# A change to a kernel

A Trainium2 kernel in Tile. Each change is traced through the code before it is run; then its result is given, and at the end why.

## The inputs

From the reference program:

~~~python
D_MODEL = 1024
BATCH = 1
SEQ = 1024
DEPTH = 1
N_Q_HEADS = 8
N_KV_HEADS = 2
HEAD_DIM = 64
ATTN_WIDTH = N_Q_HEADS * HEAD_DIM
KV_WIDTH = N_KV_HEADS * HEAD_DIM
WINDOW = 128
BLOCK = 128
ROPE_THETA = 500000.0
ROPE_DIM = HEAD_DIM // 4
CONV_WIDTH = D_MODEL - ATTN_WIDTH
CONV_GROUPS = 8
CONV_WIDTH_K = 31
MIX_WIDTH = ATTN_WIDTH + CONV_WIDTH
IN_WIDTH = ATTN_WIDTH + 2 * KV_WIDTH + 2 * CONV_WIDTH
PEER_HEADS = 8
N_KEYS = 128
N_EXPERTS = N_KEYS * N_KEYS
PEER_QUERY_DIM = 256
PEER_HALF = PEER_QUERY_DIM // 2
PEER_TOPK = 16
PEER_CHUNK = 128
PLE_DIM = 256
DEEPNORM_ALPHA = (2 * DEPTH) ** 0.25
DEEPNORM_BETA = (8 * DEPTH) ** -0.25
LN_EPS = 1e-5
NEG_INF = -1e30
kernel_name = "hymba_conv_swa_sink_peer_deepnorm_ple"
_drawn_inputs = setup_inputs
def setup_inputs(seed: int = 0) -> dict:
    key = jax.random.key(seed)
    ks = jax.random.split(key, 24)
    f32 = jnp.float32
    nrm = lambda k, shape, scale: jax.random.normal(k, shape, f32) * scale
    x = jax.random.normal(ks[0], (BATCH, SEQ, D_MODEL), f32)
    p = jax.random.normal(ks[1], (DEPTH, BATCH, SEQ, PLE_DIM), f32)
    offsets = jax.random.randint(ks[2], (BATCH,), 0, 1024, dtype=jnp.int32)
    positions = (offsets[:, None] + jnp.arange(SEQ, dtype=jnp.int32)[None, :]).astype(jnp.int32)
    return {
        "x": x,
        "p": p,
        "positions": positions,
        "w_in": nrm(ks[3], (DEPTH, D_MODEL, IN_WIDTH), D_MODEL ** -0.5),
        "sinks": nrm(ks[4], (DEPTH, N_Q_HEADS), 0.5),
        "conv_w": nrm(ks[5], (DEPTH, CONV_WIDTH_K, CONV_WIDTH), CONV_WIDTH_K ** -0.5),
        "conv_b": nrm(ks[6], (DEPTH, CONV_WIDTH), 0.01),
        "conv_ln_g": 1.0 + nrm(ks[7], (DEPTH, CONV_WIDTH), 0.02),
        "conv_ln_b": nrm(ks[8], (DEPTH, CONV_WIDTH), 0.01),
        "w_out": nrm(ks[9], (DEPTH, MIX_WIDTH, D_MODEL), DEEPNORM_BETA * MIX_WIDTH ** -0.5),
        "ln1_g": 1.0 + nrm(ks[10], (DEPTH, D_MODEL), 0.02),
        "ln1_b": nrm(ks[11], (DEPTH, D_MODEL), 0.01),
        "peer_query": nrm(ks[12], (DEPTH, D_MODEL, PEER_HEADS * PEER_QUERY_DIM), D_MODEL ** -0.5),
        "peer_keys": nrm(ks[13], (DEPTH, PEER_HEADS, 2, N_KEYS, PEER_HALF), PEER_HALF ** -0.5),
        "peer_u": nrm(ks[14], (DEPTH, N_EXPERTS, D_MODEL), D_MODEL ** -0.5),
        "peer_v": nrm(ks[15], (DEPTH, N_EXPERTS, D_MODEL), DEEPNORM_BETA * PEER_HEADS ** -0.5),
        "ple_proj": nrm(ks[16], (DEPTH, PLE_DIM, D_MODEL), DEEPNORM_BETA * PLE_DIM ** -0.5),
        "ple_gate": nrm(ks[17], (DEPTH, D_MODEL, D_MODEL), D_MODEL ** -0.5),
        "ln2_g": 1.0 + nrm(ks[18], (DEPTH, D_MODEL), 0.02),
        "ln2_b": nrm(ks[19], (DEPTH, D_MODEL), 0.01),
    }
def setup_inputs(seed=0):
    import zlib
    import numpy as np
    out = dict(_drawn_inputs(seed))
    spreads = {}
    factors = {'sinks': 200.0,
     'conv_b': 7.847,
     'conv_ln_g': 18.649,
     'conv_ln_b': 93.215,
     'ln1_b': 4.152,
     'ln2_g': 24.713,
     'ln2_b': 48.14}
    for name, (base, spread) in spreads.items():
        noise = np.random.default_rng([zlib.crc32(name.encode()), seed]).standard_normal(out[name].shape)
        drawn = base * np.exp(spread * noise) if base else spread * noise
        out[name] = __import__('jax').numpy.asarray(drawn.astype(out[name].dtype))
    for name, factor in factors.items():
        out[name] = (out[name] * factor).astype(out[name].dtype)
    return out
~~~

## The kernel

This version passes the check below.

~~~python
import contextlib
import numpy as np
import concourse.bass as bass
import concourse.tile as tile
from concourse import mybir
from concourse.masks import make_identity
F32 = mybir.dt.float32
F32R = mybir.dt.float32r
BF = mybir.dt.bfloat16
I32 = mybir.dt.int32
U32 = mybir.dt.uint32
AF = mybir.ActivationFunctionType
OP = mybir.AluOpType
AX = mybir.AxisListType
PSUM = bass.MemoryType.PSUM
DRAM = bass.MemoryType.DRAM
P = 128
T = 1024
NT = T // P
D = 1024
KD = D // P
ALPHA = float(2.0 ** 0.25)
EPS = 1e-5
TAPS = 31
HALO = TAPS - 1
ROWS = [16, 8, 5, 4, 3, 2, 2, 2, 1, 1, 1, 1, 1, 1, 1, 1]
STARTS = [int(v) for v in np.concatenate([[0], np.cumsum(ROWS)[:-1]])]
NC = sum(ROWS)
LOW = -3.0e38
NA = 3
ND = (NT - NA) * P
GA, GB = list(range(NA)), list(range(NA, NT))
TB = 32
GPAD = 1024
SB = 16
UB = 7
ROWLAG = 3
LAG = 2
AHEAD = 3
SPILL = 80
SET, RING = 3, 7
GG = 2
PAGES, WPAGES, RAWS, GEB, OB = 5, 6, 3, 3, 3
ORDER = "x0:3|k:1|c0:5|t0:1|c0:1|t0:1|c0:2|x1:4|q0:3|x1:1|q0:1|t0:1|q0:2|t0:1|c1:2|t0:2|c1:1|t1:2|t0:1|a0:1|t0:1|c1:1|t0:1|a0:1|c1:1|t0:1|q1:1|t0:1|a0:1|t1:2|t0:4|q1:2|a0:4|t1:3|a0:1|l0:1|t1:1|l0:1|q1:3|c1:1|l0:1|c1:1|t0:1|l0:1|t1:1|a1:1|c1:1|l0:1|t1:1|w0:1|a1:1|t1:1|w0:1|a1:2|t1:1|a1:1|w0:1|t1:2|a1:1|t1:1|w0:3|a1:1|w0:1|a1:1|t1:1|w0:1|a1:1|n0:1|a1:3|n0:1|l1:4|n0:1|y:1|l1:2|y:2|l1:2|y:3|w1:2|l1:1|w1:6|y:1|n1:1|y:1|n1:1|y:2|n1:1|y:2|n1:1|y:1|n1:1|y:3|u:1|h:4|u:1|h:3|u:1|h:5|u:1|h:1|u:1|h:1|u:1|h:1|u:1|h:1|u:1|h:1|u:1|h:1|u:1|h:1|u:4|h:5|g:1"
UA, UQ, UC, UF = 14, 9, 14, 3
RQ, RC, RG, RU = 105, 5, 160, 180
TIE = 4
RX = 2
ZC = 3
TC = dict(schedule_with_timeline_sim=True)
def two_pi_parts():
    parts, rest = [], 2.0 * np.pi
    for step in (2.0 ** -2, 2.0 ** -5, 2.0 ** -15, 2.0 ** -22):
        c = np.floor(rest / step) * step
        parts.append(float(c))
        rest -= c
    parts.append(float(np.float32(rest)))
    return parts
def n_split(n):
    k = -(-n // 512)
    while n % k or (n // k) % 2:
        k += 1
    return [(i * (n // k), n // k) for i in range(k)]
def run(gen):
    for _ in gen:
        pass
def chain(*gens):
    for g in gens:
        yield from g
def weave(*streams):
    live = [[g, n, 0] for g, n in streams if n]
    while live:
        s = min(live, key=lambda v: (v[2] + 0.5) / v[1])
        if s[2] == s[1] or next(s[0], 0) == 0:
            live.remove(s)
        s[2] += 1
def layer(tc, io):
    nc = tc.nc
    out = io["out"]
    w_in, w_out, w_q = io["w_in"][0], io["w_out"][0], io["peer_query"][0]
    x_d, u_d, v_d = io["x"][0], io["peer_u"][0], io["peer_v"][0]
    groups = [GA, GB]
    stack = contextlib.ExitStack()
    C = stack.enter_context(tc.tile_pool(name="const", bufs=1))
    DR = stack.enter_context(tc.tile_pool(name="dram", bufs=1, space=DRAM))
    X = stack.enter_context(tc.tile_pool(name="resid", bufs=1))
    opened = []
    def pool(name, side):
        p = tc.tile_pool(name=name, bufs=1, side=side, reuse_waits="tile")
        opened.append(p)
        return p, p.__enter__()
    def close(p):
        opened.remove(p)
        p.__exit__(None, None, None)
    x1_dr = DR.tile([NA * P, D], F32, name="x1_dr")
    r_dr = DR.tile([NA * P, D], F32, name="r_dr")
    g_dr = DR.tile([ND // TB, P, P * TB + GPAD], F32, name="g_dr")
    e_dr = DR.tile([P, P, ND], F32, name="e_dr")
    def banks(name):
        p = tc.tile_pool(name=name, bufs=2, space=PSUM, reuse_waits="tile")
        opened.append(p)
        return p, p.__enter__()
    PP_p, PP = banks("psum")
    def pt():
        return PP.tile([P, 512], F32, name="pt")
    def behind(ins, marks, n):
        if n and len(marks) >= n:
            tc.add_manual_dep(ins.ins, marks[-n].ins.name,
                              mybir.DependencyInfo(mybir.DependencyClass.NoSync, mybir.DependencyReason.DATA),
                              reason="order of the streams")
    def ph():
        return PP.tile([P, 512], F32, name="ph", bufs=4)
    def pv():
        return PP.tile([P, 512], F32, name="pv")
    def sub(eng, o, a, b):
        return eng.tensor_tensor(o, a, b, op=OP.subtract)
    def split(hi, lo, src, eng):
        nc.scalar.copy(hi, src)
        return sub(eng, lo, src, hi.bitcast(F32))
    def mm3(ps, lh, ll, rh, rl, first, last):
        nc.tensor.matmul(ps, lh, rh, start=first, stop=False)
        nc.tensor.matmul(ps, lh, rl, start=False, stop=False)
        nc.tensor.matmul(ps, ll, rh, start=False, stop=last)
    ident = C.tile([P, P], F32, name="ident")
    make_identity(nc, ident)
    minus = C.tile([P, P], F32R, name="minus")
    nc.scalar.activation(minus, ident, AF.Copy, scale=-1.0)
    iota_b = C.tile([P, P], BF, name="iota_b")
    gat = {i: C.tile([P, P], F32, name=f"gat{i}") for i in range(NT)}
    ids = {i: C.tile([P, P], I32, name=f"ids{i}") for i in GA}
    i1b = {i: C.tile([P, P], BF, name=f"i1b{i}") for i in GB}
    i2b = {i: C.tile([P, P], BF, name=f"i2b{i}") for i in GB}
    acc = {i: X.tile([P, D], F32, name=f"acc{i}") for i in GB}
    AB_p, AB_ = pool("front_b", "right")
    act = [None, tuple(AB_.tile([P, KD, ND], F32R, name=f"act{c}") for c in "hl")]
    AF_p, AF_ = pool("front_a", "left")
    act[0] = tuple(AF_.tile([P, KD, NA * P], F32R, name=f"acta{c}") for c in "hl")
    work = {i: acc[i] if i in acc else AF_.tile([P, D], F32, name=f"work{i}") for i in range(NT)}
    PG_p, PG = pool("pages", "right")
    WP_p, WP = pool("wpages", "right")
    def page(shape, dt, name):
        return PG.tile(shape, dt, name=name, tag="page", bufs=PAGES)
    def wpage(shape, dt, name):
        return WP.tile(shape, dt, name=name, tag="wpage", bufs=WPAGES)
    def kv(shape, name):
        return WP.tile(shape, F32, name=name, tag="kv", bufs=3)
    def bcast(src, name, pool_=None):
        t = page([P, src.shape[0]], F32, name) if pool_ is None else pool_.tile([P, src.shape[0]], F32, name=name)
        nc.sync.dma_start(t, src.partition_broadcast(P))
        return t
    W, W_ = pool("front", "right")
    stack.enter_context(tc.manual_schedule(engines={mybir.EngineType.Pool}))
    iot = page([P, P], I32, "iot")
    nc.gpsimd.iota(iot, pattern=[[1, P]], base=0, channel_multiplier=0)
    nc.vector.tensor_copy(iota_b, iot)
    mask = W_.tile([P, 2 * P], BF, name="mask")
    nc.gpsimd.memset(mask, 0.0)
    nc.gpsimd.affine_select(out=mask[:, :P], in_=mask[:, :P], compare_op=OP.is_gt, fill=-1e30, base=0,
                            pattern=[[1, P]], channel_multiplier=-1)
    nc.gpsimd.affine_select(out=mask[:, P:], in_=mask[:, P:], compare_op=OP.is_ge, fill=-1e30, base=0,
                            pattern=[[-1, P]], channel_multiplier=1)
    ones = W_.tile([P, P], F32, name="ones")
    nc.gpsimd.memset(ones, 1.0 / 512.0)
    halo = W_.tile([P, 4, HALO], F32, name="halo")
    nc.gpsimd.memset(halo, 0.0)
    kT, vt = {}, {}
    chan = W_.tile([P, 3, 4], F32, name="chan")
    cw = W_.tile([P, 4, TAPS], F32, name="cw")
    sink = bcast(io["sinks"][0], "sink", W_)
    trig = W_.tile([P, 2, NT, 8], F32, name="trig")
    def constants():
        for j, n in enumerate(("conv_b", "conv_ln_g", "conv_ln_b")):
            nc.sync.dma_start(chan[:, j, :], io[n][0].rearrange("(b p) -> p b", p=P))
        cw_raw = page([TAPS, 512], F32, "cw_raw")
        nc.sync.dma_start(cw_raw, io["conv_w"][0])
        ps = pt()
        for b in range(4):
            nc.tensor.transpose(ps[:, b * 32:b * 32 + TAPS], cw_raw[:, b * P:(b + 1) * P], ident[:TAPS, :TAPS])
        nc.scalar.copy(cw, ps[:, :128].rearrange("p (b k) -> p b k", b=4)[:, :, :TAPS])
        pos_i = W_.tile([P, NT], I32, name="pos_i")
        nc.sync.dma_start(pos_i, io["positions"][0].rearrange("(n p) -> p n", p=P))
        pos_f = W_.tile([P, NT], F32, name="pos_f")
        nc.vector.tensor_copy(pos_f, pos_i)
        freq = W_.tile([P, 8], F32, name="freq")
        inv = np.float32(500000.0) ** (-np.arange(8, dtype=np.float32) * np.float32(2.0 / 16))
        for j in range(8):
            nc.gpsimd.memset(freq[:, j:j + 1], float(np.float32(inv[j])))
        ang = W_.tile([P, NT, 8], F32, name="ang")
        nc.vector.tensor_tensor(ang, pos_f[:, :, None].to_broadcast([P, NT, 8]),
                                freq[:, None, :].to_broadcast([P, NT, 8]), op=OP.mult)
        magic = float(1.5 * 2 ** 23)
        for j, (quarter, shift) in enumerate(((0.25, float(np.pi / 2)), (0.0, 0.0))):
            k_t = W_.tile([P, NT, 8], F32, name="k_t")
            nc.vector.tensor_scalar(k_t, ang, float(1.0 / (2.0 * np.pi)), quarter, op0=OP.mult, op1=OP.add)
            nc.vector.tensor_scalar(k_t, k_t, magic, None, op0=OP.add)
            nc.vector.tensor_scalar(k_t, k_t, magic, None, op0=OP.subtract)
            r_t = trig[:, j]
            src = ang
            for c in two_pi_parts():
                nc.vector.scalar_tensor_tensor(r_t, k_t, -c, src, op0=OP.mult, op1=OP.add)
                src = r_t
            if shift:
                nc.vector.tensor_scalar(r_t, r_t, shift, None, op0=OP.add)
            nc.vector.tensor_scalar(r_t, r_t, 3.1415925, -3.1415925, op0=OP.min, op1=OP.max)
        nc.scalar.activation(trig, trig, AF.Sin)
    def transposes(dst, j, src):
        sl = slice(j * P, (j + 1) * P)
        for h in range(0, KD, 4):
            ps = pt()
            for k in range(4):
                nc.tensor.transpose(ps[:, k * P:(k + 1) * P], src[:, (h + k) * P:(h + k + 1) * P], ident)
            split(dst[0][:, h:h + 4, sl], dst[1][:, h:h + 4, sl], ps.rearrange("p (k t) -> p k t", k=4), nc.vector)
    def w_split(src, k, n):
        raw = wpage([P, k, n], F32, "wraw")
        nc.sync.dma_start(raw, src.rearrange("(k p) n -> p k n", p=P))
        hi = wpage([P, k, n], F32R, "wh")
        lo = wpage([P, k, n], F32R, "wl")
        split(hi, lo, raw, nc.vector)
        return hi, lo
    def by_token(gi, src, c0, cn, sink_fn):
        g, (aH, aL) = groups[gi], act[gi]
        pss = [(ph() if j < 4 else pv())[:, :cn] for j in range(len(g))]
        kn = D // cn
        for kq in range(KD // kn):
            wh, wl = w_split(src[P * kn * kq:P * kn * (kq + 1), c0:c0 + cn], kn, cn)
            for j in range(len(g)):
                sl = slice(j * P, (j + 1) * P)
                for k in range(kn):
                    kk = kn * kq + k
                    mm3(pss[j], aH[:, kk, sl], aL[:, kk, sl], wh[:, k, :], wl[:, k, :], kk == 0, kk == KD - 1)
                if kk == KD - 1:
                    sink_fn(g[j], pss[j])
            yield
    def by_channel(gi, src, c0, sink_fn):
        aH, aL = act[gi]
        wh, wl = w_split(src[:, c0:c0 + P], KD, P)
        for (t0, tn) in n_split(len(groups[gi]) * P):
            ps = ph()[:, :tn]
            for k in range(KD):
                mm3(ps, wh[:, k, :], wl[:, k, :], aH[:, k, t0:t0 + tn], aL[:, k, t0:t0 + tn], k == 0, k == KD - 1)
            sink_fn(ps, t0, tn)
    def s_x(gi):
        for j, i in enumerate(groups[gi]):
            xt = page([P, D], F32, "xt")
            nc.sync.dma_start(xt, x_d[i * P:(i + 1) * P, :])
            transposes(act[gi], j, xt)
            yield
    def s_qkv(gi):
        def put_q(i, ps):
            nc.scalar.copy(work[i][:, :512], ps)
        def put_kv(i, ps):
            nc.scalar.copy(
                work[i][:, 512:768].rearrange("p (g u d) -> p g u d", g=2, u=2),
                ps[:, :P].rearrange("p (g d) -> p g d", g=2)[:, :, None, :].to_broadcast([P, 2, 2, 64]))
            vt[i] = work[i][:, 768:896] if i != NA - 1 else W_.tile([P, P], F32, name="vlast")
            nc.scalar.copy(vt[i], ps[:, P:])
        yield from by_token(gi, w_in, 512, 256, put_kv)
        yield from by_token(gi, w_in, 0, 512, put_q)
    cv, cin = {}, {}
    def s_conv(gi):
        n = len(groups[gi]) * P
        for bl in range(4):
            sg = W_.tile([P, n], F32, name="sg", bufs=3)
            by_channel(
                gi, w_in, 1280 + P * bl,
                lambda ps, t0, tn: nc.scalar.activation(sg[:, t0:t0 + tn], ps, AF.Sigmoid))
            yield
            hc = cin[gi, bl] = kv([P, HALO + n], "hc")
            nc.vector.tensor_copy(hc[:, :HALO], halo[:, bl, :])
            by_channel(
                gi, w_in, 768 + P * bl,
                lambda ps, t0, tn: nc.vector.tensor_tensor(hc[:, HALO + t0:HALO + t0 + tn], ps, sg[:, t0:t0 + tn],
                                                           op=OP.mult))
            if gi == 0:
                nc.vector.tensor_copy(halo[:, bl, :], hc[:, n:n + HALO])
            yield
    def s_taps(gi):
        n = len(groups[gi]) * P
        cv[gi] = W_.tile([P, 4, n], F32, name="cv", tag=f"cv{gi}")
        for bl in range(4):
            hc, o = cin[gi, bl], cv[gi][:, bl, :]
            for t in range(TAPS):
                if t == 0:
                    nc.vector.tensor_scalar(o, hc[:, :n], cw[:, bl, 0:1], chan[:, 0, bl:bl + 1], op0=OP.mult, op1=OP.add)
                else:
                    nc.vector.scalar_tensor_tensor(o, hc[:, t:t + n], cw[:, bl, t:t + 1], o, op0=OP.mult, op1=OP.add)
                if t % 8 == 6:
                    yield
    def s_att(gi):
        later = []
        for j, i in enumerate(groups[gi]):
            qkv = work[i]
            rv = qkv[:, :768].rearrange("p (h d) -> p h d", d=64)
            cos = trig[:, 0, i, None, :].to_broadcast([P, 12, 8])
            sin = trig[:, 1, i, None, :].to_broadcast([P, 12, 8])
            tm = W_.tile([P, 4, 12, 8], F32, name="rot")
            nc.gpsimd.tensor_tensor(tm[:, 0], rv[:, :, 0:8], cos, op=OP.mult)
            nc.gpsimd.tensor_tensor(tm[:, 1], rv[:, :, 8:16], sin, op=OP.mult)
            nc.gpsimd.tensor_tensor(tm[:, 2], rv[:, :, 8:16], cos, op=OP.mult)
            nc.gpsimd.tensor_tensor(tm[:, 3], rv[:, :, 0:8], sin, op=OP.mult)
            nc.gpsimd.tensor_tensor(rv[:, :, 0:8], tm[:, 0], tm[:, 1], op=OP.subtract)
            nc.gpsimd.tensor_tensor(rv[:, :, 8:16], tm[:, 2], tm[:, 3], op=OP.add)
            qT = W_.tile([P, 4, P], F32, name="qT")
            ps = pt()
            for k in range(4):
                nc.tensor.transpose(ps[:, k * P:(k + 1) * P], qkv[:, k * P:(k + 1) * P], ident)
            nc.scalar.copy(qT, ps.rearrange("p (k t) -> p k t", k=4))
            ps = pt()
            for k in range(2):
                nc.tensor.transpose(ps[:, k * P:(k + 1) * P], qkv[:, 512 + k * P:512 + (k + 1) * P], ident)
            kT[i] = W_.tile([P, 2, P], F32, name="kT", bufs=3)
            nc.scalar.copy(kT[i], ps[:, :2 * P].rearrange("p (g t) -> p g t", g=2))
            nb = 2 if i else 1
            S = nb * P
            outs = {}
            def scores(g):
                sc = page([P, 4, 2 * P], F32, "sc")
                pse = [pt(), pt()]
                for pr in range(2):
                    for e in range(2):
                        for b in range(nb):
                            nc.tensor.matmul(pse[e][:, pr * S + b * P:pr * S + (b + 1) * P],
                                             qT[e * 64:e * 64 + 64, 2 * g + pr, :],
                                             kT[i + 1 - nb + b][e * 64:e * 64 + 64, g, :], start=True, stop=True)
                for e in range(2):
                    nc.vector.scalar_tensor_tensor(
                        sc[:, e::2, :S], pse[e][:, :2 * S].rearrange("p (r s) -> p r s", r=2), 0.125,
                        mask[:, None, 2 * P - S:].to_broadcast([P, 2, S]), op0=OP.mult, op1=OP.add)
                st = W_.tile([P, 3, 4], F32, name="st", bufs=4)
                nm, den, sk = st[:, 0], st[:, 1], st[:, 2]
                sg = sink[:, 4 * g:4 * g + 4]
                nc.vector.tensor_reduce(nm, sc[:, :, :S], axis=AX.X, op=OP.max)
                nc.vector.tensor_tensor(nm, nm, sg, op=OP.max)
                nc.vector.tensor_tensor(sk, sg, nm, op=OP.subtract)
                nc.vector.tensor_scalar(nm, nm, -1.0, None, op0=OP.mult)
                nc.scalar.activation(sk, sk, AF.Exp)
                for h in range(4):
                    nc.scalar.activation(sc[:, h, :S], sc[:, h, :S], AF.Exp, bias=nm[:, h:h + 1],
                                         accum_out=den[:, h:h + 1])
                nc.vector.tensor_tensor(den, den, sk, op=OP.add)
                nc.vector.reciprocal(den, den)
                for h in range(4):
                    nc.scalar.mul(sc[:, h, :S], sc[:, h, :S], den[:, h:h + 1])
                return sc
            def values(g, sc, i=i, j=j, nb=nb, outs=outs):
                if g == 0:
                    outs[0] = pv().rearrange("p (k t) -> p k t", k=4)
                po = outs[0]
                pT = page([P, 2, 2, 2, P], F32, "pT")
                for b in range(nb):
                    ps = pt()
                    for h in range(4):
                        nc.tensor.transpose(ps[:, h * P:(h + 1) * P], sc[:, h, b * P:(b + 1) * P], ident)
                    nc.scalar.copy(pT[:, b], ps.rearrange("p (k e t) -> p e k t", e=2, t=P))
                for e in range(2):
                    for b in range(nb):
                        nc.tensor.matmul(po[e * 64:e * 64 + 64, 2 * g:2 * g + 2, :],
                                         vt[i + 1 - nb + b][:, g * 64:g * 64 + 64], pT[:, b, e],
                                         start=b == 0, stop=b == nb - 1)
                if g:
                    nc.scalar.copy(work[i][:, :512].rearrange("p (k t) -> p k t", k=4), po)
            for g in range(2):
                later.append((values, g, scores(g)))
                if len(later) > LAG:
                    f, *a = later.pop(0)
                    f(*a)
                yield
        while later:
            f, *a = later.pop(0)
            f(*a)
            yield
    def s_attput(gi):
        aH, aL = act[gi]
        for j, i in enumerate(groups[gi]):
            sl = slice(j * P, (j + 1) * P)
            split(aH[:, 0:4, sl], aL[:, 0:4, sl], work[i][:, :512].rearrange("p (k t) -> p k t", k=4), nc.vector)
            yield
    def s_cln(gi):
        aH, aL = act[gi]
        c = cv[gi]
        for (t0, tn) in n_split(len(groups[gi]) * P):
            sl = slice(t0, t0 + tn)
            ps = pv()[:, :tn]
            for b in range(4):
                nc.tensor.matmul(ps, ones, c[:, b, sl], start=b == 0, stop=b == 3)
            for b in range(4):
                nc.vector.tensor_tensor(c[:, b, sl], c[:, b, sl], ps, op=OP.subtract)
            ps = pv()[:, :tn]
            for b in range(4):
                sq = page([P, tn], F32, "sq")
                nc.scalar.activation(sq, c[:, b, sl], AF.Square)
                nc.tensor.matmul(ps, ones, sq, start=b == 0, stop=b == 3)
            yield
            rstd = page([P, tn], F32, "rstd")
            nc.vector.tensor_scalar(rstd, ps, EPS, None, op0=OP.add)
            nc.scalar.activation(rstd, rstd, AF.Sqrt)
            nc.vector.reciprocal(rstd, rstd)
            for b in range(4):
                nc.vector.tensor_tensor(c[:, b, sl], c[:, b, sl], rstd, op=OP.mult)
                nc.scalar.activation(c[:, b, sl], c[:, b, sl], AF.Silu, bias=chan[:, 2, b:b + 1],
                                     scale=chan[:, 1, b:b + 1])
                split(aH[:, 4 + b, sl], aL[:, 4 + b, sl], c[:, b, sl], nc.gpsimd)
            yield
    def s_wout(gi):
        for c in range(2):
            cs = slice(512 * c, 512 * c + 512)
            def put(i, ps):
                xc = page([P, 512], F32, "xc")
                nc.sync.dma_start(xc, x_d[i * P:(i + 1) * P, cs])
                nc.vector.scalar_tensor_tensor(work[i][:, cs], xc, ALPHA, ps, op0=OP.mult, op1=OP.add)
            yield from by_token(gi, w_out, 512 * c, 512, put)
    def layer_norm_stats(pool_, z):
        bs = pool_.tile([P, 2, 6], F32, name="bs", bufs=2)
        for h in range(2):
            nc.vector.bn_stats(bs[:, h, :], z[:, 512 * h:512 * h + 512])
        return layer_norm_aggr(pool_, bs)
    def layer_norm_aggr(pool_, bs):
        mv = pool_.tile([P, 2], F32, name="mv", bufs=6)
        nc.vector.bn_aggr(mv, bs)
        nc.vector.tensor_scalar(mv[:, 1:2], mv[:, 1:2], EPS, None, op0=OP.add)
        nc.scalar.activation(mv[:, 1:2], mv[:, 1:2], AF.Sqrt)
        nc.vector.reciprocal(mv[:, 1:2], mv[:, 1:2])
        return mv
    def layer_norm_apply(z, mv, lg, lb):
        nc.vector.scalar_tensor_tensor(z, z, mv[:, 0:1], lg, op0=OP.subtract, op1=OP.mult)
        nc.vector.scalar_tensor_tensor(z, z, mv[:, 1:2], lb, op0=OP.mult, op1=OP.add)
    def s_ln1(gi):
        lg, lb = bcast(io["ln1_g"][0], "ln1_g"), bcast(io["ln1_b"][0], "ln1_b")
        st = {i: layer_norm_stats(W_, work[i]) for i in groups[gi]}
        for j, i in enumerate(groups[gi]):
            layer_norm_apply(work[i], st[i], lg, lb)
            transposes(act[gi], j, work[i])
            if gi == 0:
                nc.sync.dma_start(x1_dr[i * P:(i + 1) * P, :], work[i])
            else:
                nc.scalar.activation(work[i], work[i], AF.Copy, scale=ALPHA)
            yield
    def top16(todo, n):
        ts = [W_.tile([P, n], F32, name=f"rep{n}", bufs=2 if n == P else 4) for _ in todo]
        for s, v, ix in todo:
            nc.vector.max(v[:, 0:8], s)
        for s, v, ix in todo:
            nc.vector.max_index(ix[:, 0:8], v[:, 0:8], s)
        for t, (s, v, ix) in zip(ts, todo):
            nc.vector.match_replace(t, v[:, 0:8], s, LOW)
        for t, (s, v, ix) in zip(ts, todo):
            nc.vector.max(v[:, 8:16], t)
        for t, (s, v, ix) in zip(ts, todo):
            nc.vector.max_index(ix[:, 8:16], v[:, 8:16], t)
    tv, ti = {}, {}
    def s_query(gi):
        g = groups[gi]
        n = len(g) * P
        top = W_.tile([P, 2, len(g), 8, 2, 16], U32, name="top", tag=f"cv{gi}")
        for j, i in enumerate(g):
            tv[i], ti[i] = top[:, 0, j].bitcast(F32), top[:, 1, j]
        for h in range(8):
            kr = W_.tile([P, 2, P], F32, name="kr")
            nc.sync.dma_start(kr, io["peer_keys"][0][h].rearrange("s n c -> n s c"))
            ps = pt()
            for s in range(2):
                nc.tensor.transpose(ps[:, s * P:(s + 1) * P], kr[:, s, :], ident)
            keysT = W_.tile([P, 2, P], F32, name="keysT", bufs=2)
            nc.scalar.copy(keysT, ps[:, :256].rearrange("p (s n) -> p s n", s=2))
            qs = []
            for s in range(2):
                qT = W_.tile([P, n], F32, name="sg", bufs=3)
                by_channel(gi, w_q, 256 * h + P * s, lambda ps, t0, tn: nc.scalar.copy(qT[:, t0:t0 + tn], ps))
                qs.append(qT)
                if s == 0:
                    yield
            for j, i in enumerate(g):
                ps = pv()
                for s in range(2):
                    nc.tensor.matmul(ps[:, s * P:(s + 1) * P], qs[s][:, j * P:(j + 1) * P], keysT[:, s, :],
                                     start=True, stop=True)
                S = W_.tile([P, 2, P], F32, name="S", bufs=2)
                nc.scalar.copy(S, ps[:, :256].rearrange("p (s n) -> p s n", s=2))
                top16([(S[:, s, :], tv[i][:, h, s, :], ti[i][:, h, s, :]) for s in range(2)], P)
            yield
    def tree(t, dst):
        u = wpage([P, 8, P], BF, "u")
        nc.vector.tensor_tensor(u, t[:, 0::2], t[:, 1::2], op=OP.add)
        nc.vector.tensor_tensor(t[:, :4], u[:, 0::2], u[:, 1::2], op=OP.add)
        nc.vector.tensor_tensor(u[:, :2], t[:, 0:4:2], t[:, 1:4:2], op=OP.add)
        nc.vector.tensor_tensor(dst, u[:, 0], u[:, 1], op=OP.add)
    def s_choose(gi):
        for i in groups[gi]:
            v, ix = tv[i], ti[i]
            if i in GA:
                i1b[i], i2b[i] = W_.tile([P, P], BF, name="i1a"), W_.tile([P, P], BF, name="i2a")
            ca = W_.tile([P, 8, NC], F32, name="ca")
            for a in range(5):
                nc.vector.tensor_tensor(ca[:, :, STARTS[a]:STARTS[a] + ROWS[a]], v[:, :, 1, :ROWS[a]],
                                        v[:, :, 0, a:a + 1].to_broadcast([P, 8, ROWS[a]]), op=OP.add)
            nc.vector.tensor_tensor(ca[:, :, 36:42].rearrange("p h (a b) -> p h a b", b=2),
                                    v[:, :, 1, None, 0:2].to_broadcast([P, 8, 3, 2]),
                                    v[:, :, 0, 5:8, None].to_broadcast([P, 8, 3, 2]), op=OP.add)
            nc.vector.tensor_tensor(ca[:, :, 42:50], v[:, :, 0, 8:16], v[:, :, 1, 0:1].to_broadcast([P, 8, 8]),
                                    op=OP.add)
            bv = W_.tile([P, 8, 16], F32, name="bv")
            bp = W_.tile([P, 8, 16], U32, name="bp")
            for h in range(0, 8, 4):
                yield
                top16([(ca[:, e, :], bv[:, e, :], bp[:, e, :]) for e in range(h, h + 4)], NC)
            yield
            gt = W_.tile([P, 8, 16], F32, name="gt")
            nc.vector.tensor_tensor(gt, bv, bv[:, :, 0:1].to_broadcast([P, 8, 16]), op=OP.subtract)
            nc.scalar.activation(gt, gt, AF.Exp)
            sm = W_.tile([P, 8], F32, name="sm")
            nc.vector.tensor_reduce(sm, gt, axis=AX.X, op=OP.add)
            nc.vector.reciprocal(sm, sm)
            nc.vector.tensor_tensor(gat[i].rearrange("p (j h) -> p h j", h=8), gt,
                                    sm[:, :, None].to_broadcast([P, 8, 16]), op=OP.mult)
            tb = W_.tile([P, 2, 16, 8], BF, name="tb")
            nc.vector.tensor_copy(tb, ix.rearrange("p h s a -> p s a h"))
            dt = W_.tile([P, 16, 8], BF, name="dt")
            nc.vector.tensor_copy(dt[:, 0], tb[:, 0, 0])
            nc.vector.tensor_tensor(dt[:, 1:], tb[:, 0, 1:], tb[:, 0, :15], op=OP.subtract)
            pb = W_.tile([P, P], BF, name="pb")
            nc.vector.tensor_copy(pb.rearrange("p (j h) -> p h j", h=8), bp)
            ge = wpage([P, 16, P], BF, "ge")
            d2 = wpage([P, 16, P], BF, "d2")
            nc.vector.memset(d2[:, 0], 0.0)
            yield
            for a in range(16):
                nc.vector.tensor_scalar(ge[:, a], pb, float(STARTS[a]), None, op0=OP.is_ge)
                if a:
                    nc.vector.tensor_scalar(d2[:, a], pb, float(STARTS[a]), float(ROWS[a - 1]), op0=OP.is_ge, op1=OP.mult)
            yield
            gv = ge.rearrange("p a (j h) -> p a j h", h=8)
            nc.vector.tensor_tensor(gv, gv, dt[:, :, None, :].to_broadcast([P, 16, 16, 8]), op=OP.mult)
            tree(ge, i1b[i])
            yield
            tree(d2, d2[:, 15])
            nc.vector.tensor_tensor(pb, pb, d2[:, 15], op=OP.subtract)
            for a in range(16):
                nc.vector.tensor_scalar(ge[:, a], pb, float(a), None, op0=OP.is_equal)
            yield
            nc.vector.tensor_tensor(gv, gv, tb[:, 1, :, None, :].to_broadcast([P, 16, 16, 8]), op=OP.mult)
            tree(ge, i2b[i])
            if i in GA:
                idf = W_.tile([P, P], F32, name="idf")
                nc.vector.scalar_tensor_tensor(idf, i1b[i], 128.0, i2b[i], op0=OP.mult, op1=OP.add)
                nc.vector.tensor_copy(ids[i], idf)
            yield
    spl = n_split(ND)
    raws, marks, unfinished = {}, [], []
    def u_half(c, h):
        edge = 2 * (UA + UQ + UC) - 1 + AHEAD
        if h == 0:
            raws[c] = (kv([P, D], "uraw") if 2 * c < edge else page([P, D], F32, "uraw") if 2 * c == edge else
                       VA.tile([P, D], F32, name="raw", bufs=RAWS))
            nc.sync.dma_start(raws[c], u_d[c * P:(c + 1) * P, :])
        ps = pt()
        uu = page([P, 2, 4, P], F32R, "uu")
        turned = ps.rearrange("p (k e) -> p k e", k=4)
        by_pe = c < SPILL and not (2 * c > edge and c % 2 == h == 0)
        for k in range(4):
            nc.tensor.matmul(ps[:, k * P:(k + 1) * P], raws[c][:, (4 * h + k) * P:(4 * h + k + 1) * P], ident,
                             is_transpose=True, start=k == 0, stop=k == 3 and not by_pe, skip_group_check=True)
        nc.scalar.copy(uu[:, 0], turned)
        if by_pe:
            unfinished.append((ps, uu))
        else:
            marks.append(sub(nc.vector, uu[:, 1], turned, uu[:, 0].bitcast(F32)))
        return uu
    def u_rest():
        while unfinished:
            ps, uu = unfinished.pop(0)
            nc.tensor.matmul(ps, minus, uu[:, 0].rearrange("p k e -> p (k e)"), start=False, stop=True,
                             skip_group_check=True)
            nc.scalar.copy(uu[:, 1], ps.rearrange("p (k e) -> p k e", k=4))
    def s_early():
        aH, aL = act[1]
        halves = [(c, h) for c in range(P) for h in range(2)]
        ready = []
        for n in range(AHEAD):
            ready.append(u_half(*halves[n]))
            u_rest()
        for n, (c, h) in enumerate(halves):
            u_rest()
            if n + AHEAD < len(halves):
                ready.append(u_half(*halves[n + AHEAD]))
            uu = ready.pop(0)
            if h == 0:
                pss = [ph()[:, :cn] for _, cn in spl]
            for k in range(4):
                kk = 4 * h + k
                for o, (c0, cn) in zip(pss, spl):
                    mm3(o, uu[:, 0, k, :], uu[:, 1, k, :], aH[:, kk, c0:c0 + cn], aL[:, kk, c0:c0 + cn],
                              kk == 0, kk == KD - 1)
            if h:
                ge = page([P, ND], F32, "ge") if c < UA + UQ + UC else VA.tile([P, ND], F32, name="ge", bufs=GEB)
                for o, (c0, cn) in zip(pss, spl):
                    nc.scalar.activation(ge[:, c0:c0 + cn], o, AF.Gelu)
                nc.sync.dma_start(e_dr[c], ge)
                yield
    def s_gates(S_):
        iota4 = S_.tile([P, 4, P], BF, name="iota4")
        nc.vector.tensor_copy(iota4, iota_b[:, None, :].to_broadcast([P, 4, P]))
        def pairs(a):
            return a.rearrange("p e (n d) -> p e n d", d=2)
        for j, i in enumerate(GB):
            f = S_.tile([P, 2, P], F32, name="f")
            nc.vector.tensor_copy(f[:, 0], i1b[i])
            nc.vector.tensor_copy(f[:, 1], i2b[i])
            ps = pt()
            for k, src in enumerate((f[:, 0], f[:, 1], gat[i])):
                nc.tensor.transpose(ps[:, k * P:(k + 1) * P], src, ident)
            sT = S_.tile([P, 4, P, 2], BF, name="sT", bufs=2)
            def twice(a):
                return a[..., None].to_broadcast([*a.shape, 2])
            nc.scalar.copy(sT[:, 0:3], twice(ps[:, :384].rearrange("p (k t) -> p k t", k=3)))
            rest = S_.tile([P, P], F32, name="rest", bufs=2)
            nc.vector.tensor_tensor(rest, ps[:, 256:384], sT[:, 2, :, 0], op=OP.subtract)
            nc.vector.tensor_copy(sT[:, 3], twice(rest))
            nc.vector.tensor_tensor(rest, rest, sT[:, 3, :, 0], op=OP.subtract)
            for tb in range(P // TB):
                stage = S_.tile([P, P, TB], F32, name="stage", bufs=2)
                for q in range(TB // 4):
                    t = tb * TB + 4 * q
                    def col(k):
                        return sT[:, k, t:t + 4, None, :].to_broadcast([P, 4, P // 2, 2])
                    oo = S_.tile([P, 2, 4, P], BF, name="oo", bufs=2)
                    for k in range(2):
                        nc.vector.tensor_tensor(pairs(oo[:, k]), pairs(iota4), col(k), op=OP.is_equal)
                    o2 = S_.tile([P, 3, 4, P], BF, name="o2", bufs=OB)
                    for m in range(2):
                        mark = nc.vector.tensor_tensor(pairs(o2[:, m]), pairs(oo[:, 1]), col(2 + m), op=OP.mult)
                    for e in range(4):
                        nc.scalar.mul(o2[:, 2, e], oo[:, 1, e], rest[:, t + e:t + e + 1])
                    marks.append(mark)
                    ps = pv()
                    for e in range(4):
                        for m in range(3):
                            nc.tensor.matmul(ps[:, e * P:(e + 1) * P], o2[:, m, e], oo[:, 0, e],
                                             start=m == 0, stop=m == 2)
                    nc.scalar.copy(stage[:, :, 4 * q:4 * q + 4], ps.rearrange("p (t n) -> p n t", t=4))
                    if q == TB // 4 - 1:
                        nc.sync.dma_start(g_dr[j * (P // TB) + tb, :, :P * TB].rearrange("i (c t) -> i c t", t=TB), stage)
                    yield
    def s_gather():
        for i in GA:
            x1 = G.tile([P, D], F32, name="x1")
            nc.sync.dma_start(x1, x1_dr[i * P:(i + 1) * P, :])
            ag = G.tile([P, D], F32, name="ag")
            nc.scalar.activation(ag, x1, AF.Copy, scale=ALPHA)
            blocks = {}
            def fetch(table, s):
                t = G.tile([P, D], F32, name="row", bufs=UB)
                nc.gpsimd.indirect_dma_start(out=t, out_offset=None, in_=table,
                                             in_offset=bass.IndirectOffsetOnAxis(ap=ids[i][:, s:s + 1], axis=0))
                return t
            def u_use(b, e, u):
                if e == 0:
                    blocks[b] = C.tile([P, SB], F32, name="hb", bufs=3)
                hb = blocks[b]
                behind(nc.vector.scalar_tensor_tensor(u, u, 1.0, x1, op0=OP.mult, op1=OP.mult,
                                                      accum_out=hb[:, e:e + 1]), marks, TIE)
                if e == SB - 1:
                    nc.scalar.activation(hb, hb, AF.Gelu)
            def v_use(b, e, v):
                if e == 0:
                    nc.vector.tensor_tensor(blocks[b], blocks[b], gat[i][:, b * SB:(b + 1) * SB], op=OP.mult)
                behind(nc.vector.scalar_tensor_tensor(ag, v, blocks[b][:, e:e + 1], ag, op0=OP.mult, op1=OP.add),
                       marks, TIE)
            order = []
            for n in range(P + SB + 2):
                if n < P:
                    order.append((u_use, u_d, n))
                if n >= SB + 2:
                    order.append((v_use, v_d, n - SB - 2))
            late = []
            for f, table, n in order:
                late.append((f, *divmod(n, SB), fetch(table, n)))
                if len(late) > ROWLAG:
                    g, *a = late.pop(0)
                    g(*a)
                yield
            for g, *a in late:
                g(*a)
            nc.sync.dma_start(r_dr[i * P:(i + 1) * P, :], ag)
    rows = s_gather()
    G_p = G = None
    def s_swap():
        nonlocal G_p, G
        close(AF_p)
        G_p, G = pool("gather", "left")
        yield
    nA, nB = len(GA), len(GB)
    early = s_early()
    def const():
        constants()
        yield
    streams = dict(x0=s_x(0), x1=s_x(1), k=const(), c0=s_conv(0), c1=s_conv(1), t0=s_taps(0), t1=s_taps(1), q0=s_qkv(0), q1=s_qkv(1),
                   a0=s_att(0), a1=s_att(1), l0=chain(s_attput(0), s_cln(0)), l1=chain(s_attput(1), s_cln(1)),
                   w0=s_wout(0), w1=s_wout(1), n0=s_ln1(0), n1=s_ln1(1), y=s_query(0), h=s_choose(0), u=early, g=s_swap(), r=rows)
    for part in ORDER.split("|"):
        weave(*((streams[v.split(":")[0]], int(v.split(":")[1])) for v in part.split()))
    for v in streams:
        if v not in "ur":
            assert next(streams[v], 0) == 0, v
    weave((s_query(1), 16), (early, UQ), (rows, RQ))
    weave((s_choose(1), 8 * nB), (early, UC), (rows, RC))
    close(W)
    close(WP_p)
    VA_p, VA = pool("dense_a", "left")
    S_p, S_ = pool("spread", "left")
    weave((s_gates(S_), ND // 4), (early, SPILL - UF - UA - UQ - UC), (rows, RG))
    close(S_p)
    NB = ND // TB
    GT_p, GT = pool("spread_gates", "left")
    gts = {}
    def gates(c):
        m = min(GG * SET, P - c)
        gts[c] = GT.tile([P, NB, GG * SET, TB], F32, name="gt", bufs=2)
        nc.sync.dma_start(gts[c][:, :, :m, :], g_dr[:, :, c * TB:(c + m) * TB].rearrange("b i (a t) -> i b a t", t=TB))
    left = P * 2 * NA - RQ - RC - RG - sum(int(v[2:]) for w in ORDER.split("|") for v in w.split() if v[0] == "r")
    weave((early, P - SPILL + UF), (rows, RU))
    left -= RU
    run(early)
    close(PG_p)
    close(AB_p)
    V_p, V = pool("dense_v", "right")
    close(PP_p)
    PO_p, PO = banks("sums")
    outs = [(j, h) for j in range(nB) for h in range(2)]
    whole, part = outs[:7], outs[7:]
    turn = [part[0], *whole[0:2], part[1], *whole[2:4], part[2], *whole[4:7]]
    sums = {o: PO.tile([P, 512], F32, name=f"sum{n}", bufs=1) for n, o in enumerate(whole)}
    A_hi, A_lo, V_hi, V_lo = {}, {}, {}, {}
    def v_block(c, gt, k):
        raw = VA.tile([P, D], F32, name="raw", bufs=RAWS)
        nc.sync.dma_start(raw, v_d[c * P:(c + 1) * P, :])
        V_hi[c] = V.tile([P, D], F32R, name="vh", bufs=RING)
        V_lo[c] = V.tile([P, D], F32R, name="vl", bufs=RING)
        split(V_hi[c], V_lo[c], raw, nc.vector)
        ge = VA.tile([P, ND], F32, name="ge", bufs=GEB)
        nc.sync.dma_start(ge, e_dr[c])
        v = ge.rearrange("p (b t) -> p b t", t=TB)
        nc.vector.tensor_tensor(v, v, gt[:, :, k, :], op=OP.mult)
        A_hi[c] = V.tile([P, ND], F32R, name="ah", bufs=RING)
        A_lo[c] = V.tile([P, ND], F32R, name="al", bufs=RING)
        split(A_hi[c], A_lo[c], ge, nc.vector)
    def prepare(cs):
        if cs[0] % (GG * SET) == 0 and cs[0] + GG * SET < P:
            gates(cs[0] + GG * SET)
        for c in cs:
            v_block(c, gts[c - c % (GG * SET)], c % (GG * SET))
            yield
    def products(cs, o):
        j, h = o
        i, sl, hs = GB[j], slice(j * P, (j + 1) * P), slice(512 * h, 512 * h + 512)
        ps = sums[o] if o in sums else PO.tile([P, 512], F32, name="part", bufs=1)
        for c in cs:
            mm3(ps, A_hi[c][:, sl], A_lo[c][:, sl], V_hi[c][:, hs], V_lo[c][:, hs],
                c == (0 if o in sums else cs[0]), c == (P - 1 if o in sums else cs[-1]))
        if o not in sums or cs[-1] == P - 1:
            marks.append(nc.vector.tensor_tensor(acc[i][:, hs], acc[i][:, hs], ps, op=OP.add))
    def s_dense():
        sets = [list(range(c, min(c + SET, P))) for c in range(0, P, SET)]
        gates(0)
        run(prepare(sets[0]))
        for n, cs in enumerate(sets):
            ahead = prepare(sets[n + 1]) if n + 1 < len(sets) else iter(())
            for m, o in enumerate(turn):
                products(cs, o)
                if m % 3 == 1:
                    next(ahead, None)
                yield
            run(ahead)
    dense = s_dense()
    n = len(outs) * -(-P // SET)
    weave((dense, n - RX), (rows, left))
    weave((dense, RX))
    run(rows)
    run(dense)
    close(V_p)
    close(PO_p)
    PP_p, PP = banks("psum_last")
    cn = 256
    wg, rT, r, bs = {}, {}, {}, {}
    ZR_p, ZR = pool("final_r", "right")
    def weights(c, pool_, eng):
        cs = slice(c * cn, (c + 1) * cn)
        raw = ZR.tile([P, KD + 2, cn], F32, name="wraw", bufs=1)
        nc.sync.dma_start(raw[:, :KD, :], io["ple_gate"][0][:, cs].rearrange("(k p) n -> p k n", p=P))
        nc.sync.dma_start(raw[:, KD:, :], io["ple_proj"][0][:, cs].rearrange("(k p) n -> p k n", p=P))
        wg[c] = [pool_.tile([P, KD + 2, cn], F32R, name=f"w{x}{c}") for x in "hl"]
        split(*wg[c], raw, eng)
    weights(0, ZR, nc.vector)
    lg, lb = bcast(io["ln2_g"][0], "ln2_g", ZR), bcast(io["ln2_b"][0], "ln2_b", ZR)
    close(GT_p)
    close(VA_p)
    close(G_p)
    Z_p, Z = pool("final", "left")
    def turned(i):
        if i in acc:
            r[i] = acc[i]
        else:
            r[i] = Z.tile([P, D], F32, name="r", bufs=2)
            nc.sync.dma_start(r[i], r_dr[i * P:(i + 1) * P, :])
        pi = ZR.tile([P, 256], F32, name="pi", bufs=2)
        nc.sync.dma_start(pi, io["p"][0, 0, i * P:(i + 1) * P, :])
        rT[i] = [Z.tile([P, KD + 2, P], F32R, name=f"rT{x}", bufs=ZC + 1) for x in "hl"]
        for h in range(3):
            ps = pt()
            m = 4 if h < 2 else 2
            src = r[i] if h < 2 else pi
            for k in range(m):
                kk = (4 * h + k) if h < 2 else k
                nc.tensor.transpose(ps[:, k * P:(k + 1) * P], src[:, kk * P:(kk + 1) * P], ident)
            split(rT[i][0][:, 4 * h:4 * h + m, :], rT[i][1][:, 4 * h:4 * h + m, :],
                  ps[:, :m * P].rearrange("p (k t) -> p k t", k=m), nc.vector)
        bs[i] = Z.tile([P, D // cn, 6], F32, name="bs", bufs=NT)
    def gated(i, c):
        cs = slice(c * cn, (c + 1) * cn)
        (rh, rl), (wh, wl) = rT[i], wg[c]
        ps, pp = ph()[:, :cn], pv()[:, :cn]
        for k in range(KD + 2):
            mm3(ps if k < KD else pp, rh[:, k, :], rl[:, k, :], wh[:, k, :], wl[:, k, :], k in (0, KD), k in (KD - 1, KD + 1))
        sg = Z.tile([P, cn], F32, name="sgm", bufs=2)
        nc.scalar.activation(sg, ps, AF.Sigmoid)
        nc.vector.tensor_tensor(sg, sg, pp, op=OP.mult)
        nc.vector.tensor_tensor(r[i][:, cs], r[i][:, cs], sg, op=OP.add)
        nc.vector.bn_stats(bs[i][:, c, :], r[i][:, cs])
        if c == D // cn - 1:
            mv = layer_norm_aggr(Z, bs[i])
            for h in range(2):
                hs = slice(512 * h, 512 * h + 512)
                layer_norm_apply(r[i][:, hs], mv, lg[:, hs], lb[:, hs])
                nc.sync.dma_start(out[i * P:(i + 1) * P, hs], r[i][:, hs])
    first_, rest = GB[:ZC], GB[ZC:] + GA
    for i in first_:
        turned(i)
    for c in range(D // cn):
        if c + 1 < D // cn:
            weights(c + 1, Z, nc.gpsimd)
        if c == 1:
            turned(rest[0])
        for i in first_:
            gated(i, c)
    for n, i in enumerate(rest):
        if n + 1 < len(rest):
            turned(rest[n + 1])
        for c in range(D // cn):
            gated(i, c)
    close(ZR_p)
    close(Z_p)
    close(PP_p)
    stack.close()
_INS = ["x", "p", "positions", "w_in", "sinks", "conv_w", "conv_b", "conv_ln_g", "conv_ln_b", "w_out", "ln1_g", "ln1_b",
        "peer_query", "peer_keys", "peer_u", "peer_v", "ple_proj", "ple_gate", "ln2_g", "ln2_b"]
def kernel(**inputs):
    import concourse.bacc as bacc
    from concourse.bass_utils import run_bass_kernel_spmd
    nc = bacc.Bacc("TRN2", target_bir_lowering=False, num_devices=1)
    arrays, io = {}, {}
    for name in _INS:
        a = np.ascontiguousarray(inputs[name])
        arrays[f"in_{name}_dram"] = a
        io[name] = nc.dram_tensor(f"in_{name}_dram", a.shape, mybir.dt.from_np(a.dtype), kind="ExternalInput").ap()
    io["out"] = nc.dram_tensor("out_0_dram", (1, T, D), F32, kind="ExternalOutput").ap()[0]
    with tile.TileContext(nc, **TC) as tc:
        layer(tc, io)
    r = run_bass_kernel_spmd(nc, [arrays], core_ids=[0])
    return r.results[0]["out_0_dram"]
~~~

## The check

Each version is built for the chip and then run in the instruction-level simulator with its race detector on. The run must end, and the outputs must be finite and agree with the reference within bounds. A version can fail by a data race, a semaphore race, a deadlock, NaN or inf, wrong values, a read of memory that it has not written, or a refusal by the build. The simulator fills memory that was never written with NaN and refuses most reads of bytes that still belong to an earlier tile. Tile gives a tile its slot at its first write; tiles of one tag take their slots in the order in which the code first writes them, while other ready work may be reordered; a deadlock over slots is found when the kernel is built.

## Change 1, to the kernel above

~~~diff
--- before.py
+++ after.py
@@ -35,6 +35,7 @@
 SB = 16
 UB = 7
 ROWLAG = 3
+PE_TAPS = [(1, 2), (1, 3)]
 LAG = 2
 AHEAD = 3
 SPILL = 80
@@ -279,6 +280,21 @@
         cv[gi] = W_.tile([P, 4, n], F32, name="cv", tag=f"cv{gi}")
         for bl in range(4):
             hc, o = cin[gi, bl], cv[gi][:, bl, :]
+            if (gi, bl) in PE_TAPS:
+                pss = [ph()[:, :tn] for _, tn in n_split(n)]
+                for c0 in range(0, TAPS, 8):
+                    m = min(8, TAPS - c0)
+                    diag = page([P, 8, P], F32, "diag")
+                    nc.vector.tensor_tensor(diag[:, :m], ident[:, None, :].to_broadcast([P, m, P]),
+                                            cw[:, bl, c0:c0 + m, None].to_broadcast([P, m, P]), op=OP.mult)
+                    for t in range(c0, c0 + m):
+                        for ps, (t0, tn) in zip(pss, n_split(n)):
+                            nc.tensor.matmul(ps, diag[:, t - c0], hc[:, t + t0:t + t0 + tn], start=t == 0, stop=t == TAPS - 1)
+                    if c0 + m == TAPS:
+                        for ps, (t0, tn) in zip(pss, n_split(n)):
+                            nc.scalar.activation(o[:, t0:t0 + tn], ps, AF.Identity, bias=chan[:, 0, bl:bl + 1])
+                    yield
+                continue
             for t in range(TAPS):
                 if t == 0:
                     nc.vector.tensor_scalar(o, hc[:, :n], cw[:, bl, 0:1], chan[:, 0, bl:bl + 1], op0=OP.mult, op1=OP.add)
~~~

### Trace

1. The diff, hunk by hunk.
 - `PE_TAPS = [(1, 2), (1, 3)]`: a constant naming group 1, channel blocks 2 and 3.
 - `pss = [ph()[:, :tn] for _, tn in n_split(n)]`: takes PSUM tiles of tag `ph` (4 buffers), held over the chunk loop.
 - `diag = page([P, 8, P], F32, "diag")`: takes tiles of tag `page` (`PAGES` = 5).
 - The matmuls read `diag` and `hc`, and write `pss`.
 - `nc.scalar.activation(o[...], ps, AF.Identity, bias=...)` writes `cv[1]`.
 - `yield` then `continue` replace the VectorE taps of those two blocks.

2. Shapes. For `gi` = 1, n = 5 × 128 = 640, and `n_split(640)` gives (0, 320) and (320, 320). Each output is 320 fp32, inside one 2 KiB bank. `hc` is [128, 670]; the last read is t = 30, t0 = 320, columns 350 to 669, in bounds. `diag` is 8 × 128 × 4 = 4096 bytes per partition, the same as `sc` and `xt` of that tag, so the page slot does not grow. Closed.

3. Arithmetic. `ident` broadcast times `cw[:, bl, c0:c0+m]` puts cw[p, t] on the diagonal of plane t - c0, so `lhsT.T @ rhs` gives cw[p, t]·hc[p, t + col]. `start` is set at t = 0 only and `stop` at t = 30 only. The two outputs lie in separate tiles, hence separate banks, so the `first_mm` of one does not clear the other's bits, as the Trainium skill's PSUM page describes zero regions per bank. The last chunk has c0 = 24 and m = 7; planes 0 to 6 are written and planes 0 to 6 are read. The ScalarE evacuation adds `chan[:, 0, bl]`, the conv bias, as before. Operands are legal: VectorE writes SBUF, TensorE writes PSUM, ScalarE reads PSUM.

4. Step counts. The old loop yielded at t = 6, 14, 22, 30: four times a block. The new one yields after c0 = 0, 8, 16, 24: four also. The 16 steps of `t1` in `ORDER` still use the stream up, and its assert holds.

5. Where the new steps fall. The `t1` entries sum 2, 2, 3, 1 to step 8, so block 2 is steps 9 to 12 and block 3 is steps 13 to 16. From step 9, `ORDER` reads: t1(9), a1(1), c1(8), l0, t1(10), w0(1), a1(2), t1(11), w0(2), a1(3,4), t1(12), a1(5), w0(3), t1(13,14), a1(6), t1(15), w0(4,5,6), a1(7), w0, a1(8), t1(16). `hc` of block 2 comes from c1 step 6 and that of block 3 from c1 step 8, both earlier than their readers.

6. Suspicion: can `ph` run out? Name block 2's tiles A0, A1; c1 step 8 takes C0, C1; w0 step 1 takes W0, W1, W2, since `by_token` for three token blocks uses `ph` for each. Order of first writes: A0, A1, C0, C1, W0, W1, W2. C0 and C1 are released once VectorE has read them, so W0 and W1 go there. W2 needs A0 or A1, which are released by t1 step 12. Does step 12 depend on W2? Block 2's chunks need only `hc`, `cw`, `ident` and `diag` pages; the pages between (`sc`, `pT`, `rstd`) come from streams that use `pt` and `pv`. The A matmuls are independent ready work and may pass the blocked W2 matmul. This half closes.

7. Block 3: tiles B0, B1, first written in t1 step 13, after W2. A0 and A1 have been released: one slot holds W2, the other goes to B0. Live are W0, W1, W2, B0: four of four. B1 must have the slot of some W. W's accumulation runs over four steps (`kn` = 1024 // 512 = 2, `KD // kn` = 4), and the sink fires at step 4, coded after t1 step 15. B0 cannot free its slot earlier, because it needs all 31 taps, the last in t1 step 16. So B1 waits for `put` on one of the W tiles.

8. What does `put` need? `xc = page([P, 512], F32, "xc")` precedes its reading of `ps`, and `xc` has the same tag as `diag`. Its first write must follow those of every page tile earlier in the code.

9. Pages by code order around block 3. `s_att(1)` keeps `LAG` = 2 pending scores: a1 step 5 writes sc5, then pT for score 3, leaving sc4 and sc5 pending. Then t1(13) writes diagB0, t1(14) diagB1, a1(6) sc6 followed by pT4, t1(15) diagB2, and w0(4) xc0.

10. Can diagB0 be released? Its readers include the matmuls of both B0 and B1 for taps 0 to 7. B1's matmuls have no slot, so diagB0 stays; diagB1 likewise, for taps 8 to 15.

11. Count at pT4. Held pages: sc4 (its reader is the transposes of `values`, which release it only after all `nb` passes, whose copies write pT4), sc5 (read only in a1 step 7), diagB0, diagB1, sc6 (read in a1 step 8). That is five of five. pT4 needs a sixth. sc4 waits for pT4; diagB0 and diagB1 wait for B1; sc5 and sc6 wait for pT tiles later in the tag's order.

12. Does anything break the ring? B1 needs a W release; that needs `put`; `put` needs xc0; xc0 follows pT4 and diagB2 in the `page` order; pT4 needs a page; the pages wait for B1. Reordering other ready work does not help, since first writes within a tag keep code order. Even if pT4 and sc4 were granted and freed, sc5, sc6, diagB0, diagB1 and diagB2 would again fill five slots ahead of xc0. The cycle closes on every schedule.

13. In the version before the change, these `t1` steps held neither `ph` nor `page`, so neither edge of the ring existed; the faulty edges are both new.

14. Weighing. Values, bounds and bank use are sound on the lines traced, and block 2 gets through. Block 3 holds two `ph` tiles beside w0's three and pins `diag` pages ahead of the `xc` that would release them. The forecast is a slot deadlock, found when the kernel is built.

Verdict before the run: it deadlocks (chance of passing: 4 in 100).

### Result

The version deadlocked.

~~~text
DeadlockException: Deadlock detected!
Tile kr_3285 (needed by I-3286, InstDMACopy from kernel.py::475) is waiting for a slot of tag 'kr' (without tag= or offset=, a tile's tag is its name) of pool 'front' (bufs=1); all of that tag's slots are held by kr_3137.
Tile uraw_4738 (needed by I-4739, InstDMACopy from kernel.py::570) is waiting for a slot of tag 'kv' of pool 'wpages' (bufs=3); all of that tag's slots are held by hc_2108, uraw_4672, uraw_4692.
Tile ph_2526 (needed by I-2530, InstMatmult from kernel.py::292) is waiting for a slot of tag 'ph' (without tag= or offset=, a tile's tag is its name) of pool 'psum' (bufs=4); all of that tag's slots are held by ph_2206, ph_2207, ph_2208, ph_2525.
Tile xc_2640 (needed by I-2641, InstDMACopy from kernel.py::425) is waiting for a slot of tag 'page' of pool 'pages' (bufs=5); all of that tag's slots are held by diag_2527, diag_2545, diag_2610, sc_2454, sc_2563.
Tile wl_2781 (needed by I-2783, InstTensorTensor from kernel.py::117) is waiting for a slot of tag 'wpage' of pool 'wpages' (bufs=6); all of that tag's slots are held by wh_2666, wh_2690, wh_2780, wl_2667, wl_2691, wraw_2778.
Tile pt_2762 (needed by I-2763, InstMatmult from kernel.py::369) is waiting for a slot of tag 'pt' (without tag= or offset=, a tile's tag is its name) of pool 'psum' (bufs=2); all of that tag's slots are held by pt_2732, pt_2733.
If the tiles on a line above must be live at the same time, raise bufs= for their tag or give some of them another tag.
  line 881, in kernel: with tile.TileContext(nc, **TC) as tc:
~~~

## Why change 1 failed

Another version passed the same check. Against the failing version:

~~~diff
--- before.py
+++ after.py
@@ -290,10 +290,9 @@
                     for t in range(c0, c0 + m):
                         for ps, (t0, tn) in zip(pss, n_split(n)):
                             nc.tensor.matmul(ps, diag[:, t - c0], hc[:, t + t0:t + t0 + tn], start=t == 0, stop=t == TAPS - 1)
-                    if c0 + m == TAPS:
-                        for ps, (t0, tn) in zip(pss, n_split(n)):
-                            nc.scalar.activation(o[:, t0:t0 + tn], ps, AF.Identity, bias=chan[:, 0, bl:bl + 1])
-                    yield
+                for ps, (t0, tn) in zip(pss, n_split(n)):
+                    nc.scalar.activation(o[:, t0:t0 + tn], ps, AF.Identity, bias=chan[:, 0, bl:bl + 1])
+                yield
                 continue
             for t in range(TAPS):
                 if t == 0:
@@ -302,6 +301,8 @@
                     nc.vector.scalar_tensor_tensor(o, hc[:, t:t + n], cw[:, bl, t:t + 1], o, op0=OP.mult, op1=OP.add)
                 if t % 8 == 6:
                     yield
+        for _ in range(3 * sum(g == gi for g, _ in PE_TAPS)):
+            yield
     def s_att(gi):
         later = []
         for j, i in enumerate(groups[gi]):
~~~

The ring lies between the tags `ph` and `page`. The block-3 steps of `t1` are spread by a `yield` after each `diag` chunk, while `pss` stays open. `ORDER` puts `w0` steps 1 to 3 before them, so three `ph` tiles of `s_wout(0)` (ph_2206, ph_2207, ph_2208) are live; the block's first output, ph_2525, takes the fourth slot and ph_2526 waits.

Only `put` frees one of the three, and it first writes `xc`. In code order xc_2640 comes after sc_2454, diag_2527, diag_2545, sc_2563 and diag_2610, which fill all five pages. The diag tiles wait for ph_2526's matmuls. The sc tiles wait for `values` transposes, blocked at pt_2762, likely behind the next `scores` call's pair pt_2732 and pt_2733, whose `sc` queues behind xc_2640. The rule, tag slots going in code order of first writes, is stated under "The check"; the message gives only the waiting tiles and the holders.

The repair cures it. All four chunks and the evacuation stand in one step, so block 2 is step 9 and block 3 step 10, the latter after `c1` step 8 and both before `w0` step 1. No `ph` tile of `w0` or `xc` falls inside a block. The six added yields keep the stream at 4 + 4 + 1 + 1 + 6 = 16 steps.

On a chip. The build stops while the instructions are being ordered, so no program exists and nothing reaches a chip.

The trace in hindsight. The cause was reached; steps 7 and 12 decide it, and the five holders in step 12 are exactly those in the message.

Step 11 is false: "which release it only after all `nb` passes, whose copies write pT4", and "pT4 needs a sixth". The transposes of both passes write `pt`, which has two slots, so sc4 can finish before `pT`'s first write. The message shows diag_2610, coded after that `pT`, holding a page, so pT4 was served. The tile refused is xc_2640. Step 12's link "pT4 needs a page; the pages wait for B1" falls with it; what holds in that step is its fallback, that sc5, sc6 and the three diag tiles fill the five slots ahead of xc0.

Step 11's "sc5 and sc6 wait for pT tiles" is also false: the refused tile of the pending transposes is pt_2762, with both `pt` slots held.

The result settles that the W tiles and B0 fill `ph`.

To carry over. When a step that holds PSUM tiles across yields is woven with other streams, list the live tiles of each shared tag in code order at every yield, and check that no tile's release needs a later first write in a tag filled by tiles that themselves wait for that release.
